# Rework of the final post-norm and residual tail of the second FFN: paired vector adds, gain scaling moved to the scalar engine, filler matmuls before the last norm sum

A Trainium2 kernel in raw Bass, reviewed for correctness before it was run.

## The reference

~~~python
import jax, jax.numpy as jnp
from jax import lax
import numpy as np
D_MODEL = 1024
BATCH = 1
SEQ = 512
DEPTH = 1
DEC_BATCH = 8
DEC_SEQ = 4
PAST_LEN = 4096
PAGE_SIZE = 128
H_A = 4
DV_A = D_MODEL // H_A
DK_A = DV_A // 2
CHUNK = 64
F_BIAS_LO = 3.0
F_BIAS_HI = 6.0
V_DIM = 128
H_B = D_MODEL // V_DIM
NOPE_DIM = 128
ROPE_DIM = 64
Q_LORA = 256
KV_LORA = 128
ROPE_THETA = 10000.0
Q_BLOCK = 128
SM_SCALE = (NOPE_DIM + ROPE_DIM) ** -0.5
D_FF = 2816
EPS = 1e-6
POOL_NUM = 5
POOL_DEN = 4
IN_SPLITS = (H_A * DK_A, H_A * DK_A, H_A * DV_A, H_A, H_A, H_A * DV_A, Q_LORA, KV_LORA, ROPE_DIM, D_MODEL, D_MODEL)
IN_COLS = 2 * H_A * DK_A + 2 * H_A * DV_A + 2 * H_A + Q_LORA + KV_LORA + ROPE_DIM + 2 * D_MODEL
kernel_name = "mlstm_mla_macaron_sandwich_step"
def rmsnorm(x, g):
    xf = x.astype(jnp.float32)
    y = xf * lax.rsqrt(jnp.mean(xf * xf, axis=-1, keepdims=True) + EPS)
    return (y * g.astype(jnp.float32)).astype(x.dtype)
def swiglu(x, w_gu, w_down):
    g, u = jnp.split(x @ w_gu, 2, axis=-1)
    return (jax.nn.silu(g) * u) @ w_down
def rope(x, pos):
    half = ROPE_DIM // 2
    inv_freq = ROPE_THETA ** (-jnp.arange(half, dtype=jnp.float32) / half)
    ang = pos.astype(jnp.float32)[:, None] * inv_freq[None, :]
    cos = jnp.cos(ang)[None, :, None, :]
    sin = jnp.sin(ang)[None, :, None, :]
    xf = x.astype(jnp.float32)
    x1, x2 = xf[..., :half], xf[..., half:]
    return jnp.concatenate([x1 * cos - x2 * sin, x2 * cos + x1 * sin], axis=-1).astype(x.dtype)
def mlstm_chunkwise(q, k, v, i_pre, logf, C0, n0, m0):
    B, T, H, _ = q.shape
    L = CHUNK if T % CHUNK == 0 else T
    nc = T // L
    def to_chunks(a):
        a = a.astype(jnp.float32).reshape((B, nc, L) + a.shape[2:])
        return jnp.moveaxis(a, (1, 3), (0, 2))
    causal = jnp.tril(jnp.ones((L, L), dtype=bool))
    def step(carry, inp):
        C, n, m = carry
        qc, kc, vc, ic, fc = inp
        b = jnp.cumsum(fc, axis=-1)
        D = b[..., :, None] - b[..., None, :] + ic[..., None, :]
        D = jnp.where(causal, D, -jnp.inf)
        m_inter = b + m[..., None]
        m_t = jnp.maximum(m_inter, jnp.max(D, axis=-1))
        w = jnp.exp(D - m_t[..., None])
        inter = jnp.exp(m_inter - m_t)
        s = jnp.einsum('bhtd,bhsd->bhts', qc, kc) * w
        num = jnp.einsum('bhts,bhsv->bhtv', s, vc) + inter[..., None] * jnp.einsum('bhvd,bhtd->bhtv', C, qc)
        den = jnp.sum(s, axis=-1) + inter * jnp.einsum('bhd,bhtd->bht', n, qc)
        h = num / jnp.maximum(jnp.abs(den), jnp.exp(-m_t))[..., None]
        bL = b[..., -1]
        g = bL[..., None] - b + ic
        m_new = jnp.maximum(bL + m, jnp.max(g, axis=-1))
        a = jnp.exp(g - m_new[..., None])
        decay = jnp.exp(bL + m - m_new)
        C_new = decay[..., None, None] * C + jnp.einsum('bhs,bhsv,bhsd->bhvd', a, vc, kc)
        n_new = decay[..., None] * n + jnp.einsum('bhs,bhsd->bhd', a, kc)
        return (C_new, n_new, m_new), h
    carry0 = (C0.astype(jnp.float32), n0.astype(jnp.float32), m0.astype(jnp.float32))
    (C, n, m), hs = lax.scan(step, carry0, (to_chunks(q), to_chunks(k), to_chunks(v), to_chunks(i_pre), to_chunks(logf)))
    hs = jnp.moveaxis(hs, (0, 2), (1, 3)).reshape(B, T, H, v.shape[-1])
    return hs.astype(v.dtype), (C, n, m)
def mla_scores(q_lat, q_rope, ckv, krope):
    s = jnp.einsum('bthc,bsc->bhts', q_lat, ckv) + jnp.einsum('bthr,bsr->bhts', q_rope, krope)
    return s.astype(jnp.float32) * SM_SCALE
def mla_prompt(q_lat, q_rope, ckv, krope):
    B, T, H, C = q_lat.shape
    nb = T // Q_BLOCK
    kpos = jnp.arange(T)
    def blk(i):
        start = i * Q_BLOCK
        ql = lax.dynamic_slice_in_dim(q_lat, start, Q_BLOCK, axis=1)
        qr = lax.dynamic_slice_in_dim(q_rope, start, Q_BLOCK, axis=1)
        s = mla_scores(ql, qr, ckv, krope)
        qpos = start + jnp.arange(Q_BLOCK)
        s = jnp.where(kpos[None, :] <= qpos[:, None], s, -jnp.inf)
        p = jax.nn.softmax(s, axis=-1).astype(ckv.dtype)
        return jnp.einsum('bhts,bsc->bthc', p, ckv)
    o = lax.map(blk, jnp.arange(nb))
    return jnp.moveaxis(o, 0, 1).reshape(B, T, H, C)
def mla_sample(q_lat, q_rope, ckv_past, kr_past, ckv_new, kr_new):
    T = q_lat.shape[1]
    P = ckv_past.shape[1]
    s_past = mla_scores(q_lat, q_rope, ckv_past, kr_past)
    s_new = mla_scores(q_lat, q_rope, ckv_new, kr_new)
    s_new = jnp.where(jnp.tril(jnp.ones((T, T), dtype=bool)), s_new, -jnp.inf)
    p = jax.nn.softmax(jnp.concatenate([s_past, s_new], axis=-1), axis=-1).astype(ckv_new.dtype)
    return jnp.einsum('bhts,bsc->bthc', p[..., :P], ckv_past) + jnp.einsum('bhts,bsc->bthc', p[..., P:], ckv_new)
def mixer(h, pos, C0, n0, m0, ckv_past, kr_past, lw):
    B, T, _ = h.shape
    proj = h @ lw['w_in']
    parts = []
    off = 0
    for width in IN_SPLITS:
        parts.append(proj[..., off:off + width])
        off += width
    qa, ka, va, ip, fp, oa, cq, ckv, kr, ga, gb = parts
    qa = qa.reshape(B, T, H_A, DK_A)
    ka = ka.reshape(B, T, H_A, DK_A) * (DK_A ** -0.5)
    va = va.reshape(B, T, H_A, DV_A)
    gates = jnp.concatenate([ip, fp], axis=-1).astype(jnp.float32) + lw['b_gates'].astype(jnp.float32)
    i_pre = gates[..., :H_A]
    logf = jax.nn.log_sigmoid(gates[..., H_A:])
    ha, (C, n, m) = mlstm_chunkwise(qa, ka, va, i_pre, logf, C0, n0, m0)
    ha = rmsnorm(ha, lw['norm_mlstm_h'].reshape(H_A, DV_A)).reshape(B, T, D_MODEL)
    y_a = jax.nn.sigmoid(oa) * ha
    cq = rmsnorm(cq, lw['norm_q_lat'])
    q = (cq @ lw['w_uq']).reshape(B, T, H_B, NOPE_DIM + ROPE_DIM)
    q_nope = q[..., :NOPE_DIM]
    q_rope = rope(q[..., NOPE_DIM:], pos)
    ckv = rmsnorm(ckv, lw['norm_kv_lat'])
    kr = rope(kr[:, :, None, :], pos)[:, :, 0, :]
    q_lat = jnp.einsum('bthd,chd->bthc', q_nope, lw['w_uk'])
    if ckv_past is None:
        o_lat = mla_prompt(q_lat, q_rope, ckv, kr)
    else:
        o_lat = mla_sample(q_lat, q_rope, ckv_past, kr_past, ckv, kr)
    y_b = jnp.einsum('bthc,chd->bthd', o_lat, lw['w_uv']).reshape(B, T, D_MODEL)
    merged = jax.nn.sigmoid(ga) * y_a + jax.nn.sigmoid(gb) * y_b
    return merged @ lw['w_out'], (ckv, kr, C, n, m)
def trunk_layer(x, pos, C0, n0, m0, ckv_past, kr_past, lw):
    f1 = swiglu(rmsnorm(x, lw['norm_ffn1_pre']), lw['w_ffn1_gu'], lw['w_ffn1_down'])
    x = x + 0.5 * rmsnorm(f1, lw['norm_ffn1_post'])
    mix, state = mixer(rmsnorm(x, lw['norm_mix_pre']), pos, C0, n0, m0, ckv_past, kr_past, lw)
    x = x + rmsnorm(mix, lw['norm_mix_post'])
    f2 = swiglu(rmsnorm(x, lw['norm_ffn2_pre']), lw['w_ffn2_gu'], lw['w_ffn2_down'])
    x = x + 0.5 * rmsnorm(f2, lw['norm_ffn2_post'])
    return x, state
def setup_inputs(seed: int = 0) -> dict:
    key = jax.random.key(seed)
    ks = jax.random.split(key, 40)
    n_pages = PAST_LEN // PAGE_SIZE
    n_pool = (DEC_BATCH * n_pages * POOL_NUM) // POOL_DEN
    def nrm(k, shape, scale):
        return jax.random.normal(k, shape, jnp.float32) * scale
    def gain(k, shape):
        return 1.0 + 0.05 * jax.random.normal(k, shape, jnp.float32)
    f_bias = jnp.linspace(F_BIAS_LO, F_BIAS_HI, H_A, dtype=jnp.float32)[None, :] + nrm(ks[30], (DEPTH, H_A), 0.1)
    i_bias = nrm(ks[31], (DEPTH, H_A), 0.1)
    page_table = jax.random.permutation(ks[7], n_pool)[: DEC_BATCH * n_pages].reshape(DEC_BATCH, n_pages).astype(jnp.int32)
    return {
        'x_prompt': nrm(ks[0], (BATCH, SEQ, D_MODEL), 1.0),
        'x_sample': nrm(ks[1], (DEC_BATCH, DEC_SEQ, D_MODEL), 1.0),
        'cache_kv_latent': nrm(ks[2], (DEPTH, n_pool, PAGE_SIZE, KV_LORA), 1.0),
        'cache_k_rope': nrm(ks[3], (DEPTH, n_pool, PAGE_SIZE, ROPE_DIM), 1.0),
        'state_mlstm_C': nrm(ks[4], (DEPTH, DEC_BATCH, H_A, DV_A, DK_A), 0.1),
        'state_mlstm_n': nrm(ks[5], (DEPTH, DEC_BATCH, H_A, DK_A), 0.5),
        'state_mlstm_m': nrm(ks[6], (DEPTH, DEC_BATCH, H_A), 1.0),
        'page_table': page_table,
        'norm_ffn1_pre': gain(ks[8], (DEPTH, D_MODEL)),
        'norm_ffn1_post': gain(ks[9], (DEPTH, D_MODEL)),
        'w_ffn1_gu': nrm(ks[10], (DEPTH, D_MODEL, 2 * D_FF), D_MODEL ** -0.5),
        'w_ffn1_down': nrm(ks[11], (DEPTH, D_FF, D_MODEL), D_FF ** -0.5),
        'norm_mix_pre': gain(ks[12], (DEPTH, D_MODEL)),
        'norm_mix_post': gain(ks[13], (DEPTH, D_MODEL)),
        'w_in': nrm(ks[14], (DEPTH, D_MODEL, IN_COLS), D_MODEL ** -0.5),
        'b_gates': jnp.concatenate([i_bias, f_bias], axis=-1),
        'w_uq': nrm(ks[15], (DEPTH, Q_LORA, H_B * (NOPE_DIM + ROPE_DIM)), Q_LORA ** -0.5),
        'norm_q_lat': gain(ks[16], (DEPTH, Q_LORA)),
        'norm_kv_lat': gain(ks[17], (DEPTH, KV_LORA)),
        'w_uk': nrm(ks[18], (DEPTH, KV_LORA, H_B, NOPE_DIM), KV_LORA ** -0.5),
        'w_uv': nrm(ks[19], (DEPTH, KV_LORA, H_B, V_DIM), KV_LORA ** -0.5),
        'norm_mlstm_h': gain(ks[20], (DEPTH, H_A * DV_A)),
        'w_out': nrm(ks[21], (DEPTH, D_MODEL, D_MODEL), D_MODEL ** -0.5),
        'norm_ffn2_pre': gain(ks[22], (DEPTH, D_MODEL)),
        'norm_ffn2_post': gain(ks[23], (DEPTH, D_MODEL)),
        'w_ffn2_gu': nrm(ks[24], (DEPTH, D_MODEL, 2 * D_FF), D_MODEL ** -0.5),
        'w_ffn2_down': nrm(ks[25], (DEPTH, D_FF, D_MODEL), D_FF ** -0.5),
    }
def reference(x_prompt, x_sample, cache_kv_latent, cache_k_rope, state_mlstm_C, state_mlstm_n, state_mlstm_m,
              page_table, norm_ffn1_pre, norm_ffn1_post, w_ffn1_gu, w_ffn1_down, norm_mix_pre, norm_mix_post,
              w_in, b_gates, w_uq, norm_q_lat, norm_kv_lat, w_uk, w_uv, norm_mlstm_h, w_out,
              norm_ffn2_pre, norm_ffn2_post, w_ffn2_gu, w_ffn2_down):
    B_p, T_p, _ = x_prompt.shape
    B_s, T_s, _ = x_sample.shape
    past_len = page_table.shape[1] * PAGE_SIZE
    pos_p = jnp.arange(T_p, dtype=jnp.int32)
    pos_s = past_len + jnp.arange(T_s, dtype=jnp.int32)
    zC = jnp.zeros((B_p, H_A, DV_A, DK_A), jnp.float32)
    zn = jnp.zeros((B_p, H_A, DK_A), jnp.float32)
    zm = jnp.zeros((B_p, H_A), jnp.float32)
    yp, ys = x_prompt, x_sample
    p_states, s_states = [], []
    for l in range(DEPTH):
        lw = dict(norm_ffn1_pre=norm_ffn1_pre[l], norm_ffn1_post=norm_ffn1_post[l], w_ffn1_gu=w_ffn1_gu[l],
                  w_ffn1_down=w_ffn1_down[l], norm_mix_pre=norm_mix_pre[l], norm_mix_post=norm_mix_post[l],
                  w_in=w_in[l], b_gates=b_gates[l], w_uq=w_uq[l], norm_q_lat=norm_q_lat[l],
                  norm_kv_lat=norm_kv_lat[l], w_uk=w_uk[l], w_uv=w_uv[l], norm_mlstm_h=norm_mlstm_h[l],
                  w_out=w_out[l], norm_ffn2_pre=norm_ffn2_pre[l], norm_ffn2_post=norm_ffn2_post[l],
                  w_ffn2_gu=w_ffn2_gu[l], w_ffn2_down=w_ffn2_down[l])
        yp, st_p = trunk_layer(yp, pos_p, zC, zn, zm, None, None, lw)
        p_states.append(st_p)
        ckv_past = cache_kv_latent[l][page_table].reshape(B_s, past_len, KV_LORA)
        kr_past = cache_k_rope[l][page_table].reshape(B_s, past_len, ROPE_DIM)
        ys, st_s = trunk_layer(ys, pos_s, state_mlstm_C[l], state_mlstm_n[l], state_mlstm_m[l], ckv_past, kr_past, lw)
        s_states.append(st_s)
    p_kv = jnp.stack([s[0] for s in p_states])
    p_kr = jnp.stack([s[1] for s in p_states])
    p_C = jnp.stack([s[2] for s in p_states])
    p_n = jnp.stack([s[3] for s in p_states])
    p_m = jnp.stack([s[4] for s in p_states])
    s_kv = jnp.stack([s[0] for s in s_states])
    s_kr = jnp.stack([s[1] for s in s_states])
    s_C = jnp.stack([s[2] for s in s_states])
    s_n = jnp.stack([s[3] for s in s_states])
    s_m = jnp.stack([s[4] for s in s_states])
    return (yp, ys, p_kv, p_kr, p_C, p_n, p_m, s_kv, s_kr, s_C, s_n, s_m)
_drawn_inputs = setup_inputs
def setup_inputs(seed=0):
    import zlib
    import numpy as np
    out = dict(_drawn_inputs(seed))
    spreads = {}
    factors = {'cache_k_rope': 3.214, 'norm_q_lat': 5.906, 'norm_ffn2_post': 3.678}
    for name, (base, spread) in spreads.items():
        noise = np.random.default_rng([zlib.crc32(name.encode()), seed]).standard_normal(out[name].shape)
        drawn = base * np.exp(spread * noise) if base else spread * noise
        out[name] = __import__('jax').numpy.asarray(drawn.astype(out[name].dtype))
    for name, factor in factors.items():
        out[name] = (out[name] * factor).astype(out[name].dtype)
    return out
~~~

## The kernel before

This version passed the check below.

Parts that the change does not touch are left out, as marked.

~~~python
from contextlib import ExitStack
import concourse.bass as bass
from concourse import mybir
F32 = mybir.dt.float32
F32R = mybir.dt.float32r
I32 = mybir.dt.int32
ACT = mybir.ActivationFunctionType
ALU = mybir.AluOpType
AX = mybir.AxisListType
P = 128
D = 1024
KD = D // P
SEQ = 512
NB, TS = 8, 4
NS = NB * TS
T = SEQ + NS
HT = T // 2
FF = 2816
KF = FF // P
HA, DK, DV = 4, 128, 256
HB = 8
ROPE = 64
PAST, PAGE = 4096, 128
NPG = PAST // PAGE
NG = NB // 4
NCH = NPG // 4
PGW = PAGE + ROPE + PAGE
EPS = 1e-6
SM = float(128 + ROPE) ** -0.5
DKS = float(DK) ** -0.5
NEG = -1e30
NT = SEQ // P
HT_T = HB * TS
SBUF_START, SBUF_END = 16512, 229344
UNIT = 11 * P
NC = 10
NP = KF - NC // 2
QW = KD // 2 * P
KC = KF - KD
STAGE = {}
# ... lines 41 to 46 left out
ORDER = list(STAGE)
UNITS = _u
V_F1PRE, V_F1POST, V_MPRE, V_MPOST, V_F2PRE, V_F2POST, V_HN = (8 * i for i in range(7))
V_CQ, V_CKV, V_BI, V_BF = 56, 58, 59, 60
NV = 61
K_ID, K_PERM, K_MT, K_MQ, K_COS, K_SIN, K_BM, K_SMQ, K_SEL, K_SMT, K_OH = (
    0, 128, 256, 384, 512, 512 + T, 512 + 2 * T, 768 + 2 * T, 832 + 2 * T, 1344 + 2 * T, 1376 + 2 * T)
NK = K_OH + NB
PER = NCH + 1
NSEQ = NG * PER
def step_of(c):
    return c + 1 + c // NCH
IN_KIND = (["ckv", "key", "cq0", "cq1"] + ["o", "ga"] * KD + ["gb"] * KD + ["q", "k", "v0", "v1"] * HA)
IN_COLUMNS = ([0, 1, 2, 3] + list(range(20, 44)) + [n for h in range(HA) for n in (4 + h, 8 + h, 12 + 2 * h, 13 + 2 * h)])
IN_N = len(IN_KIND)
FIRST_GATE, FIRST_HEAD = 4, 4 + 3 * KD
UNIT_MM, HALF_MM = 6 * KD, 3 * KD
GATE_AT = {}
# ... lines 65 to 89 left out
def layer(nc, xT, w_gu1, w_dn1, w_in, w_out, w_gu2, w_dn2, w_pair, w_uv, vecs_d, consts_d, c0, m0_d, pages_d,
          key_t, lat, yT, ckv_out, kr_out, pC_out, pm_out, sC_out, sm_out):
    x_mid = nc.dram_tensor("x_mid", (P, KD, T), F32, kind="Internal").ap()
    g_mid = nc.dram_tensor("g_mid", (2 * KD, P, T), F32, kind="Internal").ap()
    weights = {"gu1": w_gu1, "dn1": w_dn1, "in": w_in, "out": w_out, "gu2": w_gu2, "dn2": w_dn2}
    with ExitStack() as ctx:
        def sem(name):
            return ctx.enter_context(nc.semaphore(name))
# ... lines 98 to 110 left out
        RAW_AT = cursor[0]
        raw = put("w_raw", [P, 2, UNIT])
        raw_r, raw_f = at("w_raw_r", [P, 2 * UNIT], RAW_AT, F32R), at("w_raw_f", [P, 2 * UNIT], RAW_AT)
        W_HI_AT = cursor[0]
        whi = put("w_hi", [P, 2, UNIT], F32R)
        W_LO_AT = cursor[0]
        wlo = put("w_lo", [P, 2, UNIT], F32R)
        w_pair1 = [at(f"w_pair1{i}", [P, 2 * QW], b + size([P, UNIT])) for i, b in enumerate((W_HI_AT, W_LO_AT))]
        GT_AT = cursor[0]
        gt = put("gt", [P, 2, T])
        SG_AT = cursor[0]
        sg = put("sg", [P, 2, T])
        w3hi, w3lo = at("w3_hi", [P, KD * P], SG_AT, F32R), at("w3_lo", [P, KD * P], GT_AT, F32R)
        SQ_AT = cursor[0]
# ... lines 125 to 127 left out
        RT_AT = cursor[0]
# ... lines 129 to 138 left out
        X_AT = cursor[0]
        xhi = put("x_hi", [P, KD, T], F32R)
        XL_AT = cursor[0]
# ... lines 142 to 146 left out
        Z_AT = cursor[0]
        x = put("x", [P, KD, T])
        x_r = at("x_r", [P, KD, T], Z_AT, F32R)
        H_AT = cursor[0]
# ... lines 151 to 160 left out
        PG_END = cursor[0]
# ... lines 162 to 164 left out
        OL_AT = cursor[0]
        olat = put("olat", [P, HB, T])
        W_AT = cursor[0]
# ... lines 168 to 187 left out
        OA_AT = cursor[0]
# ... lines 189 to 237 left out
        acc = [ctx.enter_context(nc.psum_tensor(f"acc{i}", [P, 2, 512], F32)) for i in range(3)]
        A = Ring([ctx.enter_context(nc.psum_tensor(f"bank_a{i}", [P, 512], F32)) for i in range(2)])
        V = Ring([acc[2][:, i, :] for i in range(2)])
# ... lines 241 to 262 left out
            A.plan([f"bm{h}", f"bs{h}", f"kt{h}", f"kts{h}"]
                   + (updates + [f"hs{h}"] if h < HA - 1 else [f"hs{h}"] + updates))
            ys = [[], [0, 1], [2, 3], [4, 5, 6, 7]][h]
            def y_names(k):
                return [f"y{k}0", f"y{k}1"] if k in ys else []
            updates = [f"u{h}{r}" for r in (0, 1, 4, 5)]
            V.plan([f"s{h}{j}" for j in range(NT)] + [f"ss{h}"] + y_names(4) + [f"cm{h}"] + [f"n{h}{i}" for i in range(NT)]
                   + y_names(5) + [f"ns{h}", f"pc{h}"] + (updates if h < HA - 1 else [])
                   + y_names(0) + y_names(2) + y_names(6) + y_names(1) + y_names(3) + y_names(7)
                   + [f"h{h}0", f"h{h}1"] + (updates if h == HA - 1 else []))
        for norm in ("mpost", "f2pre", "f2post"):
            A.plan([norm + "0", norm + "1"])
        w_landed = [sem(f"w_landed{i}") for i in range(2)]
        w_hi, w_split, w_used = sem("w_hi"), sem("w_split"), sem("w_used")
        acc_read, raw_read = sem("acc_read"), sem("raw_read")
        a_ready, a_read = sem("a_ready"), sem("a_read")
        v_ready, v_read = sem("v_ready"), sem("v_read")
        vecs_landed, x_landed, c_landed = sem("vecs_landed"), [sem(f"x_landed{i}") for i in range(4)], sem("c_landed")
        setup = sem("setup")
        sq_written, sq_added, y_squared = sem("sq_written"), sem("sq_added"), sem("y_squared")
        y_half, half_squared, half_added, x_half = sem("y_half"), sem("half_squared"), sem("half_added"), sem("x_half")
        xhi_done, x_split, x_new = sem("xhi_done"), sem("x_split"), sem("x_new")
        x_spilled, x_back, x_out = sem("x_spilled"), sem("x_back"), sem("x_out")
        vchain, achain, pchain = sem("vchain"), sem("achain"), sem("pchain")
        g_act, h_full, h_hi_done, h_ready = sem("g_act"), sem("h_full"), sem("h_hi_done"), sem("h_ready")
        d_half, d_read = sem("d_half"), sem("d_read")
        tanh_done, gate_staged = sem("tanh_done"), sem("gate_staged")
        gate_out = [sem(f"gate_out{i}") for i in range(2)]
        vt_ready, vt_read = sem("vt_ready"), sem("vt_read")
        lat_sq, lat_ready, cq_ready = sem("lat_sq"), sem("lat_ready"), sem("cq_ready")
        kr_half, kr_ready = sem("kr_half"), sem("kr_ready")
        rows_clear, vtok_ones, qrope_clear = sem("rows_clear"), sem("vtok_ones"), sem("qrope_clear")
        row_abs, row_log, row_sums, row_exp = sem("row_abs"), sem("row_log"), sem("row_sums"), sem("row_exp")
        rtok_scaled, nmd_ready, e_ready, qpad_ready, akb_ready = (
            sem("rtok_scaled"), sem("nmd_ready"), sem("e_ready"), sem("qpad_ready"), sem("akb_ready"))
        ss_ready, rs_ready, hs_ready = sem("ss_ready"), sem("rs_ready"), sem("hs_ready")
        st_landed, st_out = sem("st_landed"), sem("st_out")
        small_out = sem("small_out")
        g1_landed, g2_landed, merged = ([sem(f"g1_landed{i}") for i in range(2)], [sem(f"g2_landed{i}") for i in range(2)],
                                        sem("merged"))
        pair_landed, qr_ready, qs_done = [sem(f"pair_landed{i}") for i in range(2)], sem("qr_ready"), sem("qs_done")
        mx_ready, ex_ready, inv_ready, pr_ready = sem("mx_ready"), sem("ex_ready"), sem("inv_ready"), sem("pr_ready")
        ptab_landed, ptab_bounded, wuv_landed = sem("ptab_landed"), sem("ptab_bounded"), sem("wuv_landed")
# ... lines 306 to 329 left out
        IN_U = STAGE["in"][0]
        PR_AT = [0, P, 3 * P, 6 * P]
        def o_filled(m):
            return m + 1 + (m >= PER)
        LOG_EXP, SILU = "natural_log_exp_and_others", "silu_and_others"
        WHOLE = [(k, slice(0, T)) for k in range(KD)]
        HALF = [slice(a * HT, (a + 1) * HT) for a in range(2)]
        PARTS = [(k, HALF[0]) for k in range(4)] + [(k, HALF[1]) for k in range(4)] + WHOLE[4:]
        STEPS = dict(f1pre=WHOLE, mpre=PARTS, f2pre=PARTS)
        X_SPLIT = dict(f1pre=0, mpre=8, out=20, f2pre=28)
        X_NEW = dict(mpre=0, f2pre=12, y=24)
        SQ = dict(f1pre=0, mpre=8, f2pre=20)
        SQ_ADDED = dict(f1pre=0, f1post=8, mpre=14, mpost=26, f2pre=32, f2post=44)
        Y_SQUARES = dict(f1post=0, mpost=6, f2post=12)
        BY_HALF = dict(f1post=(0, 2), mpost=(4, 2), f2post=(8, 2))
        Y_HALF = dict(mpost=0)
        POST = dict(mpre="f1post", f2pre="mpost")
        def f32(ap):
            return ap.bitcast(F32)
        def halves(ap):
            return ap.rearrange("p (a t) -> p a t", a=2)
        def one(ap, i):
# ... lines 352 to 419 left out
        GU_STAGE = dict(gu1=0, gu2=1)
        kept, quarter, part, gate_late = gt[:, 0, 0:HT], gt[:, 0, HT:T], gt[:, 1, 0:HT], gt[:, 1, HT:T]
        PRODUCT_OF_TILE = [1] * 2 + [2] * 4 + [3] * 4 + [4] * 4 + [5] * 2 + [6] * 2 + [7] * 4
        HALF_C = KC // 2
        DIRECT = list(range(HALF_C)) + list(range(KF // 2, KF // 2 + HALF_C))
        def hole(base, slot):
            return base + (slot * UNIT + KC // 2 * P) * 4
        XS_AT = Z_AT + size([P, KD // 2, T])
        BLOCK_AT = {A11: (hole(RAW_AT, 0), hole(RAW_AT, 1)), A12: (hole(W_HI_AT, 0), hole(W_HI_AT, 1)),
# ... lines 429 to 435 left out
        FIRST_K, SECOND_K = slice(HALF_C, KF // 2), slice(KF // 2 + HALF_C, KF)
        DN_STAGE = dict(dn1=0, dn2=1)
        DN_NORM = dict(dn1="f1post", dn2="f2post")
        NORMAL, LAST = [A11, S1, S2, A12, S4, S3, A22], [A11, S1, S2, S4, S3, A22, A12]
        HI_FIRST = [A11, A12, A22, S1, S2, S4, S3]
        TAKE_NORMAL = ["part", "y11", "y12", "pg", "tq", "y22", "y21"]
        TAKE_LAST = ["part", "pg", "y12", "y22", "tq", "y21", "y11"]
# ... lines 443 to 459 left out
        def _(sp):
# ... lines 461 to 467 left out
            def pair_units(name, s):
# ... lines 469 to 471 left out
                else:
                    sp.wait_ge(w_used, u0 + (NC if s else 3))
                for i in range(2):
                    out = w_pair1[i][:] if s % 2 else w_pair0[:, i, :]
                    sp.dma_start(out, weights[name][NC + 2 * s + i]).then_inc(pair_raw[s % 2], 16)
            def gate_stage(name):
# ... lines 478 to 480 left out
                else:
                    weight_units(name, 0, 4)
                    sp.wait_ge(x_new, X_NEW["y"])
                    sp.dma_start(x_mid, x[:]).then_inc(x_kept, 16)
                weight_units(name, 4, 2)
# ... lines 486 to 490 left out
            def down_stage(name, q):
# ... lines 492 to 509 left out
                sp.wait_ge(dn_used, used_of(q, 3, S3))
                sp.dma_start(x[:, KD // 2:KD, :], (x_mid if q else xT)[:, KD // 2:KD, :]).then_inc(x_again2, 16)
            def weight_stage(name, start=0):
                n = STAGE[name][1]
# ... lines 514 to 529 left out
            def in_unit(i):
                U = IN_U + i
# ... lines 532 to 535 left out
            def in_feed():
                for i in range(3, IN_N):
                    for n in range(UNIT_MM):
                        if n == 0:
                            in_unit(i + 2)
                        if n == HALF_MM and i - 1 in GATE_AT:
                            g = GATE_AT[i - 1]
                            sp.wait_ge(gate_staged, g + 1)
                            sp.dma_start(g_mid[g], sq[:, g % 2, :]).then_inc(gate_out[g % 2], 16)
                        yield
            feed = in_feed()
# ... lines 547 to 549 left out
            for i in range(2, 5):
                in_unit(i)
            sp.wait_ge(w_used, IN_U)
            sp.dma_start(consts[:], consts_d).then_inc(c_landed, 16)
            sp.dma_start(sml[0:4, 40:48], m0_d).then_inc(c_landed, 16)
            sp.dma_start(wp[:], w_pair[0]).then_inc(pair_landed[0], 16)
            sp.dma_start(wp_odd[:], w_pair[1]).then_inc(pair_landed[1], 16)
            sp.wait_ge(x_new, X_NEW["f2pre"])
            sp.dma_start(x_mid, x[:]).then_inc(x_spilled, 16)
            sp.wait_ge(w_used, IN_U + 3)
            sp.dma_start(ptab[:], pages_d).then_inc(ptab_landed, 16)
            dense(UNIT_MM)
            sp.wait_ge(ptab_bounded, 1)
            sp.wait_ge(x_spilled, 16)
            sp.wait_ge(x_split, X_SPLIT["out"])
            sp.wait_ge(sq_added, SQ_ADDED["mpost"])
            dense(24)
            key_pages(sp, 0, 0)
# ... lines 568 to 633 left out
                        load_gates(2, k)
                if h == HA - 1:
                    weight_units("out", 2, 2)
                sp.wait_ge(a_read, A.taken(f"u{h}{NB - 1}"))
                sp.dma_start(sC_out[h], st[:]).then_inc(st_out, 16)
                if h + 1 < HA:
                    sp.wait_ge(st_out, 16 * (h + 1))
                    sp.dma_start(st[:], c0[h + 1]).then_inc(st_landed, 16)
                    dense(36)
                    if h:
                        sp.wait_ge(merged, 2 * h)
                        load_gates(1, h + 1)
                        for k in (2 * h, 2 * h + 1):
                            load_gates(2, k)
                    dense(48)
            sp.dma_start(pC_out, pC[:]).then_inc(small_out, 16)
            weight_stage("out", 4)
            sp.wait_ge(x_split, X_SPLIT["f2pre"])
            sp.dma_start(x[:], x_mid).then_inc(x_back, 16)
            gate_stage("gu2")
            for j in range(2):
                sp.wait_ge(x_half, 4 * j + 4)
                sp.dma_start(yT[:, 4 * j:4 * j + 4, HALF[0]], x[:, 4 * j:4 * j + 4, HALF[0]]).then_inc(x_out, 16)
            for j in range(4):
                sp.wait_ge(x_new, X_NEW["y"] + 2 * j + 2)
                sp.dma_start(yT[:, 2 * j:2 * j + 2, HALF[1]], x[:, 2 * j:2 * j + 2, HALF[1]]).then_inc(x_out, 16)
            sp.wait_ge(x_out, 16 * 6)
            sp.wait_ge(small_out, 16 * 5)
        @block.tensor
        def _(pe):
            def bank_a(name, trip=0):
                if A.earlier(name, trip) is not None:
                    pe.wait_ge(a_read, A.earlier(name, trip))
                return A.bank(name)
            def bank_v(name, trip=0):
                if V.earlier(name, trip) is not None:
                    pe.wait_ge(v_read, V.earlier(name, trip))
                return V.bank(name)
            def unit(U, slot, G, pair, hi, lo, tiles, first, last, ready=None, ready_at=0):
                pe.wait_ge(w_split, U + 1)
                if first and (not isinstance(G, int) or G >= 2):
                    pe.wait_ge(acc_read, G - 1)
                for n, k in enumerate(tiles):
                    if ready is not None:
                        pe.wait_ge(ready, ready_at + n + 1)
                    for term, (w, v) in enumerate(((whi, hi), (whi, lo), (wlo, hi))):
                        for a in range(2):
                            ins = nc.tensor.matmul(acc[pair][:, a, 0:HT], w[:, slot, n * P:(n + 1) * P],
                                                   v[:, k, a * HT:(a + 1) * HT],
                                                   start=first and n == 0 and term == 0,
                                                   stop=last and n == len(tiles) - 1 and term == 2)
                ins.then_inc(w_used, 1)
            def sum_squares(norm):
                pe.wait_ge(sq_added, SQ_ADDED[norm] + len(STEPS[norm]))
                for a in range(2):
                    b = bank_a(f"{norm}{a}")
# ... lines 690 to 696 left out
            def last_by_half(norm, units, hi, lo):
                for a in range(2):
                    for m, (U, G, pair, tiles, first, last) in enumerate(units):
# ... lines 700 to 710 left out
                        if a:
                            ins.then_inc(w_used, 1)
                        elif last:
                            ins.then_inc(y_half, 1)
            def first_three(name, norm):
                U, G = STAGE[name][0], STAGE[name][3]
# ... lines 717 to 725 left out
                def step(j, s):
                    k, cols = steps[s]
                    hi, lo = tile_of(j, k)
                    for term, (w, v) in enumerate(((hi, xhi), (hi, xlo), (lo, xhi))):
                        for a in range(2):
# ... lines 731 to 734 left out
                            if k == KD - 1 and term == 2 and (a == 1 or name == "in"):
                                ins.then_inc(w_used if a else d_half, 1)
                def ready(s):
                    pe.wait_ge(x_split, X_SPLIT[norm] + s + 1)
# ... lines 739 to 799 left out
            def down(name):
# ... lines 801 to 817 left out
                def product(p, n):
# ... lines 819 to 821 left out
                    if n == A11:
                        if p:
                            pe.wait_ge(dn_kept, 2 * (4 * q + p))
                        else:
                            pe.wait_ge(gate_done, 2 * NP * (q + 1))
                            pe.wait_ge(part_taken, 5 * NP * (q + 1))
                    elif n == S2:
                        pe.wait_ge(dn_kept, 2 * (4 * q + p) + 1)
                    elif p and n in (S1, S3):
                        pe.wait_ge(dn_taken, taken_of(q, p - 1, "part" if n == S1 else "y22"))
# ... lines 832 to 841 left out
                for p in range(4):
# ... lines 843 to 845 left out
                    for i in range(2):
                        direct(4 * p + i, (0, 1), i == 0).then_inc(w_used, 1)
                    if p:
                        pe.wait_ge(dn_taken, taken_of(q, p - 1, "y21"))
                    for i in range(2):
                        ins = direct(4 * p + 2 + i, (0,) if last else (0, 1), i == 0)
                        if not last:
                            ins.then_inc(w_used, 1)
                    for n in (LAST if last else NORMAL):
                        product(p, n)
                pe.wait_ge(dn_taken, taken_of(q, 3, "y21"))
                direct(14, (1,), False).then_inc(w_used, 1)
                pe.wait_ge(dn_taken, taken_of(q, 3, "y11"))
                direct(15, (1,), False).then_inc(w_used, 1)
            def blocks(b, srcs):
                at_col = 0
# ... lines 862 to 872 left out
            def pair_products(name, norm):
# ... lines 874 to 885 left out
                for s in range(NP):
                    g = NP * q + s
                    X, Z, Y, W = (pair_banks(s)[i] for i in (0, 2, 1, 3))
# ... lines 889 to 1229 left out
            def first_outputs():
                U = STAGE["out"][0]
# ... lines 1232 to 1234 left out
                for k0, n in ((0, 4), (4, 2), (6, 2)):
                    for j, k in ([(j, k) for k in range(k0, k0 + n) for j in range(2)] if k0 == 0 else
# ... lines 1237 to 1239 left out
                        for term, (w, v) in enumerate(((whi, xhi), (whi, xlo), (wlo, xhi))):
                            for a in range(2):
# ... lines 1242 to 1244 left out
                                if k == KD - 1 and term == 2 and a:
                                    ins.then_inc(w_used, 1)
                                yield
            out_feed = first_outputs()
# ... lines 1249 to 1298 left out
                            dense(2 * fill)
                if h:
                    outputs(2 * h - 2 if not last else 6)
                if last:
                    ahead(8)
                dense(fill)
                if h:
                    outputs(2 * h - 1 if not last else 7)
                if last:
                    ahead(14)
                dense(2 * fill)
                head_out(h)
                dense(3 * fill)
            for r in range(4):
                head_update(HA - 1, r)
            ahead(2 * UNIT_MM)
            for r in range(4, NB):
                head_update(HA - 1, r)
            dense_stage("out", None)
            gate_stage("gu2", "f2pre")
            down("dn2")
            sum_half("f2post", 1)
        @block.scalar
        def _(act):
            own = [0]
            def link(ins):
                own[0] += 1
                ins.then_inc(achain, 1)
                act.wait_ge(achain, own[0])
            def hi_part(U, slot, tiles):
                act.wait_ge(w_landed[slot], (U // 2 if isinstance(U, int) else U[0]) * 16 + 16)
                if not isinstance(U, int) or U >= 2:
                    act.wait_ge(w_used, (U if isinstance(U, int) else U[1]) - 1)
                nc.scalar.activation(whi[:, slot, 0:tiles * P], raw[:, slot, 0:tiles * P], ACT.Copy)\
                    .then_inc(w_hi, 1)
            def hi_of_first(name, j):
                U = STAGE[name][0] + j
                act.wait_ge(w_landed[j % 2], U // 2 * 16 + 16)
                if j == 0:
                    if name == "in":
                        act.wait_ge(dn_used, used_of(0, 3, S2))
                    out = w3hi[:]
                elif j == 1:
# ... lines 1342 to 1344 left out
                else:
                    if U >= 4:
                        act.wait_ge(w_used, U - 3)
                    out = whi[:, j - 2, 0:KD * P]
                nc.scalar.activation(out, raw[:, j % 2, 0:KD * P], ACT.Copy).then_inc(w_hi, 1)
            def next_unit(name, i, j, n):
# ... lines 1351 to 1357 left out
                U = first + j + 1
# ... lines 1359 to 1364 left out
            def norm_in(norm, gain, second_half=None):
                name = dict(f1pre="gu1", mpre="in", f2pre="gu2")[norm]
                for s, (k, cols) in enumerate(STEPS[norm]):
                    if norm == "f1pre":
                        act.wait_ge(x_landed[k // 2], 16)
                    else:
                        act.wait_ge(x_new, X_NEW[norm] + s + 1)
                    nc.scalar.activation(xhi[:, k, cols], x[:, k, cols], ACT.Copy, scale=vecs[:, gain + k:gain + k + 1])\
                        .then_inc(xhi_done, 1)
                    n = SQ_ADDED[norm] + s
                    if n >= 2:
                        act.wait_ge(sq_added, n - 1)
                    nc.scalar.activation(sq[:, n % 2, cols], x[:, k, cols], ACT.Square).then_inc(sq_written, 1)
                    if s == 2 and second_half:
                        second_half()
# ... lines 1380 to 1382 left out
            def inverse_half(name, out, width, a):
                act.wait_ge(a_ready, A.filled(f"{name}{a}"))
                half = out[:, HALF[a]]
                link(nc.scalar.activation(half, A.bank(f"{name}{a}")[:, 0:HT], ACT.Ln, scale=1.0 / width, bias=eps[:]))
                nc.scalar.activation(half, half, ACT.Exp, scale=-0.5).then_inc(a_read, 1)
            def inverse_root(name, out, width):
                for a in range(2):
# ... lines 1390 to 1397 left out
                for a in range(2):
                    half = out[:, a * HT:(a + 1) * HT]
                    nc.scalar.activation(half, half, ACT.Exp, scale=-0.5).then_inc(a_read, 1)
            def pair_hi_part(name, s, n):
                u0, q = STAGE[name][0], GU_STAGE[name]
# ... lines 1403 to 1405 left out
                elif s == 1:
                    act.wait_ge(w_used, u0 + NC)
                elif n in (S4, A22):
                    act.wait_ge(w_used, u0 + NC - 1)
                else:
                    act.wait_ge(w_used, u0 + 3)
                    act.wait_ge(w_split, u0 + NC)
                if n == A11:
# ... lines 1414 to 1510 left out
            def take_y(y, i, m, U, n, slot):
                act.wait_ge(w_used, U + 1)
                src = acc[m % 2][:, :, 0:HT]
                act.wait_ge(sq_added, n - 1)
                nc.scalar.activation(halves(sq[:, slot, :]), src, ACT.Square).then_inc(y_squared, 1)
                nc.scalar.activation(halves(col(y, i)), src, ACT.Copy).then_inc(acc_read, 1)
            def take_half(norm, y, m, U, a):
                n = SQ_ADDED[norm] + m
                if a == 0:
                    act.wait_ge(y_half, Y_HALF[norm] + m - KD + BY_HALF[norm][1] + 1)
                else:
                    act.wait_ge(w_used, U + 1)
                src = acc[m % 2][:, a, 0:HT]
                act.wait_ge(sq_added, n - 1)
                nc.scalar.activation(sq[:, n % 2, HALF[a]], src, ACT.Square).then_inc(half_squared, 1)
                ins = nc.scalar.activation(y[:, m, HALF[a]], src, ACT.Copy)
                if a:
                    ins.then_inc(acc_read, 1)
            def square(norm, m):
                n = SQ_ADDED[norm] + m
                act.wait_ge(sq_added, n - 1)
                nc.scalar.activation(sq[:, n % 2, :], y_ffn[:, m, :], ACT.Square).then_inc(y_squared, 1)
            def square_half(norm, m, a):
                n = SQ_ADDED[norm] + m
                act.wait_ge(sq_added, n - 1)
                nc.scalar.activation(sq[:, n % 2, HALF[a]], y_ffn[:, m, HALF[a]], ACT.Square).then_inc(half_squared, 1)
            def down(name, norm):
                u0, q = STAGE[name][0], DN_STAGE[name]
# ... lines 1539 to 1650 left out
            for n, src in enumerate((ckvraw[:], cq[:, 0, :], cq[:, 1, :])):
                nc.scalar.activation(lsq[:, n, :], src, ACT.Square).then_inc(lat_sq, 1)
            dense(24)
            for name, out, width in (("lat", rt, P), ("latq", rpost, 2 * P)):
# ... lines 1655 to 1796 left out
            def head_keys(h):
# ... lines 1798 to 1807 left out
                nc.scalar.activation(ak[:, NT, :], A.bank(f"kts{h}")[:, 0:P], ACT.Copy,
                                     scale=rtok[:, NT, 64 + h:65 + h]).then_inc(a_read, 1)
            def head_decay(h, j):
                if h or j >= 2:
# ... lines 1812 to 1839 left out
            for h in range(HA):
# ... lines 1841 to 1855 left out
                if last:
                    act.wait_ge(w_used, STAGE["out"][0])
                    next_unit("out", 0, 0, KD)
                    for k in range(4):
# ... lines 1860 to 1870 left out
            for k in range(4, KD):
                split_merged(k)
            u0, n, _, g0, _ = STAGE["out"]
            nc.scalar.preload_act_table_set(LOG_EXP)
            for m in range(KD):
                if m != 1:
                    next_unit("out", m // 4, m % 4 if m else 1, n)
                if m == 0:
                    act.wait_ge(a_ready, A.filled(f"u{HA - 1}{NB - 1}"))
                if m < KD - 2:
                    n_ = SQ_ADDED["mpost"] + m
                    take_y(y_mix, m, m, u0 + m, n_, n_ % 2)
            act.wait_ge(st_out, 16 * HA)
            for m in (KD - 2, KD - 1):
                take_half("mpost", y_mix, m, u0 + m, 0)
            hi_of_first("gu2", 1)
            inverse_half("mpost", rpost, D, 0)
            take_half("mpost", y_mix, KD - 2, u0 + KD - 2, 1)
            norm_in("f2pre", V_F2PRE, lambda: take_half("mpost", y_mix, KD - 1, u0 + KD - 1, 1))
            gate_up("gu2", "f2pre")
            down("dn2", "f2post")
            take_half("f2post", y_ffn, KD - 1, UNITS - 1, 1)
            inverse_half("f2post", rpost, D, 1)
        @block.vector
        def _(dve):
            own = [0]
            def link(ins):
                own[0] += 1
                ins.then_inc(vchain, 1)
                dve.wait_ge(vchain, own[0])
            def loop_link(trip, per, k, ins):
                ins.then_inc(vchain, 1)
                dve.wait_ge(vchain, trip * per + (own[0] + k))
            def lo_part(U, slot, tiles):
                dve.wait_ge(w_hi, U + 1)
                nc.vector.tensor_tensor(wlo[:, slot, 0:tiles * P], raw[:, slot, 0:tiles * P],
                                        f32(whi[:, slot, 0:tiles * P]), ALU.subtract).then_inc(w_split, 1)
            def lo_of_first(name, j):
                dve.wait_ge(w_hi, STAGE[name][0] + j + 1)
                if j == 1:
                    for i in range(2):
                        part = slice(i * KD // 2 * P, (i + 1) * KD // 2 * P)
                        ins = nc.vector.tensor_tensor(w4lo[i][:], raw[:, 1, part], f32(w4hi[:, part]), ALU.subtract)
# ... lines 1914 to 1917 left out
            def take_raw(name, n):
                dve.wait_ge(w_used, STAGE[name][0] + 1)
                nc.vector.tensor_copy(halves(tmp[:]), acc[0 if name == "in" else 1][:, :, 0:HT]).then_inc(raw_read, 1)
                lo_of_first(name, 3)
                dve.wait_ge(raw_read, n)
# ... lines 1923 to 1934 left out
            def add_half(norm, m, a):
                first, n_ = BY_HALF[norm]
                n, at_ = SQ_ADDED[norm] + m, first + n_ * a + m - KD + n_
                dve.wait_ge(half_squared, at_ + 1)
                dve.wait_ge(sq_added, SQ_ADDED[norm] + KD - n_)
                if at_ > first:
                    dve.wait_ge(half_added, at_)
                nc.vector.tensor_tensor(accq[:, HALF[a]], accq[:, HALF[a]], sq[:, n % 2, HALF[a]], ALU.add)\
                    .then_inc(half_added, 1)
            def norm_in(norm, gain, fresh=None):
# ... lines 1945 to 1948 left out
                for s in range(len(steps) + 1):
                    if s < len(steps) and fresh is not None:
# ... lines 1951 to 1953 left out
                        if s:
                            dve.wait_ge(x_new, X_NEW[norm] + s)
                        link(nc.vector.scalar_tensor_tensor(out=tmp[:, cols], in0=y[:, k, cols], scalar=g[:, k:k + 1],
                                                            in1=rpost[:, cols], op0=ALU.mult, op1=ALU.mult))
                        nc.vector.tensor_tensor(x[:, k, cols], x[:, k, cols], tmp[:, cols], ALU.add).then_inc(x_new, 1)
                    if s:
                        k, cols = steps[s - 1]
# ... lines 1961 to 1968 left out
                        else:
                            dve.wait_ge(sq_added, n)
                            ins = nc.vector.tensor_tensor(accq[:, cols], accq[:, cols], sq[:, n % 2, cols], ALU.add)
                        ins.then_inc(sq_added, 1)
                    if fresh is None:
                        if s == 5:
# ... lines 1975 to 1986 left out
            def pair_sum(name, s, n):
# ... lines 1988 to 1990 left out
                if n == S1:
# ... lines 1992 to 1995 left out
                    elif s == 1:
                        dve.wait_ge(w_used, u0 + NC)
                    else:
                        dve.wait_ge(pair_split, 7 * (g - 1) + S1 + 1)
# ... lines 2000 to 2021 left out
            def x_forms(q, gain):
                if q:
                    dve.wait_ge(x_kept, 16)
                for k in range(KD):
                    nc.vector.scalar_tensor_tensor(out=x[:, k, :], in0=x[:, k, :], scalar=vecs[:, gain + k:gain + k + 1],
                                                   in1=rpre[:], op0=ALU.mult, op1=ALU.mult).then_inc(x_scaled, 1)
                    yield
                b11, b12 = x[:, 0:KD // 2, HALF[0]], x[:, 0:KD // 2, HALF[1]]
# ... lines 2030 to 2053 left out
            def gate_up(name, norm, gain):
# ... lines 2055 to 2060 left out
                def evict(u):
                    dve.wait_ge(w_used, u0 + u + 1)
                    if u % 2:
                        dve.wait_ge(h_full, KF * q + u // 2)
# ... lines 2065 to 2076 left out
                def take(s, n):
                    g = NP * q + s
                    X, Y, Z, W = pair_banks(s)
# ... lines 2080 to 2094 left out
                dve.wait_ge(a_read, A.taken(f"{norm}1"))
                dve.wait_ge(w_used, u0 + 3)
                for half, pair_ in ((0, 0), (1, 2)):
                    nc.vector.tensor_tensor(halves(gt[:, half, :]), acc[pair_][:, :, 0:HT], halves(rpre[:]), ALU.mult)\
                        .then_inc(acc_read, 1)
                nc.vector.tensor_tensor(tmp[:], tmp[:], rpre[:], ALU.mult).then_inc(acc_read, 1)
                product(0, 2)
                lo_part(u0 + 4, 0, KD)
# ... lines 2103 to 2357 left out
            Z, LOG, LF, B, M, MT = range(6)
# ... lines 2359 to 2709 left out
            for k in (6, 7):
                merge(k)
                split_merged(k)
            for r_ in range(4):
                head_update(HA - 1, r_)
            next_unit("out", 0, 1)
            for r_ in range(4, NB):
                head_update(HA - 1, r_)
            for m in range(KD):
                if m > 1:
                    next_unit("out", m // 4, m % 4)
                if m < KD - 2:
                    n_ = SQ_ADDED["mpost"] + m
                    sum_square(Y_SQUARES["mpost"] + m, n_, n_ % 2, m == 0)
            for m in (KD - 2, KD - 1):
                add_half("mpost", m, 0)
            dve.wait_ge(x_back, 16)
            norm_in("f2pre", V_F2PRE, (y_mix, vecs[:, V_MPOST:V_MPOST + 8]))
            gate_up("gu2", "f2pre", V_F2PRE)
            down("dn2", "f2post")
            dve.wait_ge(x_again, 32)
            dve.wait_ge(x_again2, 32)
            for a in range(2):
                dve.wait_ge(a_read, A.taken(f"f2post{a}"))
                for k in range(KD):
                    if k or a:
                        dve.wait_ge(x_half if k == 0 or a == 0 else x_new, KD if k == 0 else k if a == 0 else X_NEW["y"] + k)
                    link(nc.vector.scalar_tensor_tensor(out=tmp[:, HALF[a]], in0=y_ffn[:, k, HALF[a]],
                                                        scalar=vhalf[:, 8 + k:9 + k], in1=rpost[:, HALF[a]],
                                                        op0=ALU.mult, op1=ALU.mult))
                    nc.vector.tensor_tensor(x[:, k, HALF[a]], x[:, k, HALF[a]], tmp[:, HALF[a]], ALU.add)\
                        .then_inc(x_new if a else x_half, 1)
                    if a == 0 and k == KD - 3:
                        add_half("f2post", KD - 2, 1)
                        add_half("f2post", KD - 1, 1)
        @block.gpsimd
        def _(pool):
            nc.gpsimd.memset(eps[:], EPS)
            nc.gpsimd.memset(ones[:], 1.0).then_inc(setup, 1)
            pool.wait_ge(w_used, IN_U)
            nc.gpsimd.memset(rows[:], 0.0).then_inc(rows_clear, 1)
            pool.wait_ge(ptab_bounded, 1)
            pool.wait_ge(x_spilled, 16)
            pool.wait_ge(x_split, X_SPLIT["out"])
            pool.wait_ge(sq_added, SQ_ADDED["mpost"])
            for c in range(NG * NCH):
                for q in range(4):
                    latent_pages(pool, c, q)
            pool.wait_ge(o_read, o_filled(NSEQ - 1))
            nc.gpsimd.memset(ssr[:], 1.0).then_inc(pchain, 1)
            pool.wait_ge(pchain, 1)
            nc.gpsimd.memset(ssr[:, 3, :], -0.5).then_inc(pchain, 1)
            for b in range(2):
                ins = nc.gpsimd.memset(vtok[:, b, :, DV:DV + 1], 1.0)
            ins.then_inc(vtok_ones, 1)
            pool.wait_ge(pchain, 2)
            for h in range(HA):
# ... lines 2767 to 2772 left out
def constants():
# ... lines 2774 to 2783 left out
    pos = np.concatenate([np.arange(SEQ), PAST + np.tile(np.arange(TS), NB)]).astype(np.float32)
    ang = (freq[:, None] * pos[None, :]).astype(np.float32)
    k[:, K_COS:K_COS + T] = np.tile(np.cos(ang), (4, 1))
    k[:, K_SIN:K_SIN + T] = np.tile(np.concatenate([-np.sin(ang), np.sin(ang)]), (2, 1))
# ... lines 2788 to 2798 left out
def kernel(**inputs):
# ... lines 2800 to 2851 left out
    for name, v in feeds:
        v = np.ascontiguousarray(v)
        arrays[f"in_{name}"] = v
        args.append(nc.dram_tensor(f"in_{name}", v.shape, mybir.dt.from_np(v.dtype), kind="ExternalInput").ap())
    for name, shape in outs:
        args.append(nc.dram_tensor(f"out_{name}", shape, F32, kind="ExternalOutput").ap())
# ... lines 2858 to 2868 left out
~~~

## The change

The tail after the second down projection is shortened. For the second token half the scalar engine multiplies `y_ffn` by the halved gain while the norm sum is still pending, so the vector engine only has to multiply by `rpost`. Products go alternately into `tmp` and `rpre`, two feature tiles per buffer, and one add then updates two tiles of `x`, so an add no longer directly follows a product that it reads. Four small matmuls into a spare PSUM bank keep the tensor engine busy before the last sum of squares, and the wait for the second half of the reloaded `x` moves to its first use.

~~~diff
--- before.py
+++ after.py
@@ -280,8 +280,9 @@
         vecs_landed, x_landed, c_landed = sem("vecs_landed"), [sem(f"x_landed{i}") for i in range(4)], sem("c_landed")
         setup = sem("setup")
         sq_written, sq_added, y_squared = sem("sq_written"), sem("sq_added"), sem("y_squared")
         y_half, half_squared, half_added, x_half = sem("y_half"), sem("half_squared"), sem("half_added"), sem("x_half")
+        y_scaled, y_ready = sem("y_scaled"), sem("y_ready")
         xhi_done, x_split, x_new = sem("xhi_done"), sem("x_split"), sem("x_new")
         x_spilled, x_back, x_out = sem("x_spilled"), sem("x_back"), sem("x_out")
         vchain, achain, pchain = sem("vchain"), sem("achain"), sem("pchain")
         g_act, h_full, h_hi_done, h_ready = sem("g_act"), sem("h_full"), sem("h_hi_done"), sem("h_ready")
@@ -651,12 +652,12 @@
             sp.wait_ge(x_split, X_SPLIT["f2pre"])
             sp.dma_start(x[:], x_mid).then_inc(x_back, 16)
             gate_stage("gu2")
             for j in range(2):
-                sp.wait_ge(x_half, 4 * j + 4)
+                sp.wait_ge(x_half, 2 * j + 2)
                 sp.dma_start(yT[:, 4 * j:4 * j + 4, HALF[0]], x[:, 4 * j:4 * j + 4, HALF[0]]).then_inc(x_out, 16)
             for j in range(4):
-                sp.wait_ge(x_new, X_NEW["y"] + 2 * j + 2)
+                sp.wait_ge(x_new, X_NEW["y"] + j + 1)
                 sp.dma_start(yT[:, 2 * j:2 * j + 2, HALF[1]], x[:, 2 * j:2 * j + 2, HALF[1]]).then_inc(x_out, 16)
             sp.wait_ge(x_out, 16 * 6)
             sp.wait_ge(small_out, 16 * 5)
         @block.tensor
@@ -1316,8 +1317,11 @@
                 head_update(HA - 1, r)
             dense_stage("out", None)
             gate_stage("gu2", "f2pre")
             down("dn2")
+            pe.wait_ge(dn_kept, 2 * 4 * 2)
+            for _ in range(4):
+                nc.tensor.matmul(acc[2][:, 0, 0:P], ones[:], ones[:], start=True, stop=True)
             sum_half("f2post", 1)
         @block.scalar
         def _(act):
             own = [0]
@@ -1888,9 +1892,17 @@
             take_half("mpost", y_mix, KD - 2, u0 + KD - 2, 1)
             norm_in("f2pre", V_F2PRE, lambda: take_half("mpost", y_mix, KD - 1, u0 + KD - 1, 1))
             gate_up("gu2", "f2pre")
             down("dn2", "f2post")
-            take_half("f2post", y_ffn, KD - 1, UNITS - 1, 1)
+            for k in range(KD - 1):
+                y = y_ffn[:, k, HALF[1]]
+                nc.scalar.activation(y, y, ACT.Copy, scale=vhalf[:, 8 + k:9 + k]).then_inc(y_scaled, 1)
+            n_ = SQ_ADDED["f2post"] + KD - 1
+            act.wait_ge(w_used, UNITS)
+            act.wait_ge(sq_added, n_ - 1)
+            late_ = acc[(KD - 1) % 2][:, 1, 0:HT]
+            nc.scalar.activation(sq[:, n_ % 2, HALF[1]], late_, ACT.Square).then_inc(half_squared, 1)
+            nc.scalar.activation(y_ffn[:, KD - 1, HALF[1]], late_, ACT.Copy, scale=vhalf[:, 15:16]).then_inc(y_scaled, 1)
             inverse_half("f2post", rpost, D, 1)
         @block.vector
         def _(dve):
             own = [0]
@@ -2727,22 +2739,40 @@
             norm_in("f2pre", V_F2PRE, (y_mix, vecs[:, V_MPOST:V_MPOST + 8]))
             gate_up("gu2", "f2pre", V_F2PRE)
             down("dn2", "f2post")
             dve.wait_ge(x_again, 32)
-            dve.wait_ge(x_again2, 32)
+            places = tmp, rpre
+            def factor(a, k):
+                out, y = places[k // 2 % 2][:, HALF[k % 2]], y_ffn[:, k, HALF[a]]
+                if k % 2 == 0 and (a or k >= 4):
+                    done = KD // 2 * a + k // 2 - 1
+                    dve.wait_ge(x_half if done <= KD // 2 else x_new,
+                                done if done <= KD // 2 else X_NEW["y"] + done - KD // 2)
+                if a:
+                    dve.wait_ge(y_scaled, k + 1)
+                    ins = nc.vector.tensor_tensor(out, y, rpost[:, HALF[1]], ALU.mult)
+                else:
+                    ins = nc.vector.scalar_tensor_tensor(out=out, in0=y, scalar=vhalf[:, 8 + k:9 + k],
+                                                         in1=rpost[:, HALF[0]], op0=ALU.mult, op1=ALU.mult)
+                ins.then_inc(y_ready, 1)
+            def add_pair(a, j):
+                if a == 0 and j == 2:
+                    dve.wait_ge(x_again2, 32)
+                dve.wait_ge(y_ready, KD * a + 2 * j + 2)
+                both = x[:, 2 * j:2 * j + 2, HALF[a]]
+                nc.vector.tensor_tensor(both, both, halves(places[j % 2][:]), ALU.add).then_inc(x_new if a else x_half, 1)
             for a in range(2):
                 dve.wait_ge(a_read, A.taken(f"f2post{a}"))
-                for k in range(KD):
-                    if k or a:
-                        dve.wait_ge(x_half if k == 0 or a == 0 else x_new, KD if k == 0 else k if a == 0 else X_NEW["y"] + k)
-                    link(nc.vector.scalar_tensor_tensor(out=tmp[:, HALF[a]], in0=y_ffn[:, k, HALF[a]],
-                                                        scalar=vhalf[:, 8 + k:9 + k], in1=rpost[:, HALF[a]],
-                                                        op0=ALU.mult, op1=ALU.mult))
-                    nc.vector.tensor_tensor(x[:, k, HALF[a]], x[:, k, HALF[a]], tmp[:, HALF[a]], ALU.add)\
-                        .then_inc(x_new if a else x_half, 1)
-                    if a == 0 and k == KD - 3:
+                factor(a, 0)
+                factor(a, 1)
+                for j in range(1, KD // 2):
+                    factor(a, 2 * j)
+                    factor(a, 2 * j + 1)
+                    add_pair(a, j - 1)
+                    if a == 0 and j == KD // 2 - 1:
                         add_half("f2post", KD - 2, 1)
                         add_half("f2post", KD - 1, 1)
+                add_pair(a, KD // 2 - 1)
         @block.gpsimd
         def _(pool):
             nc.gpsimd.memset(eps[:], EPS)
             nc.gpsimd.memset(ones[:], 1.0).then_inc(setup, 1)
~~~

## The check

The check is the build for the chip, then a run in the instruction-level simulator with its race detector on. The run must end, and the outputs must be finite and agree with the reference within bounds. The ways it can end:

A. it passes
B. a data race: two accesses to the same memory (SBUF, PSUM or DRAM) that nothing orders, a PSUM bank conflict among them
C. a semaphore race: a wait that different increments can meet, or an increment or clear that is not ordered with a wait and can change what the wait sees
D. deadlock or hang: instructions wait on each other for ever, whether the build finds the cycle, the simulator stops, or the run times out
E. NaN or inf turns up in an output or on the way
F. wrong values: finite, but they differ from the reference by more than the check allows
G. a read of memory that was never written or still holds another tile's data, or an access out of bounds
H. the build refuses the kernel: no space, an operand or instruction that the hardware rules do not allow, or a check of the builder such as low-precision accumulation
I. the chip stops the program with an error

## The review, before the run

**`tmp` and `rpre` as two buffers.** `places[k // 2 % 2][:, HALF[k % 2]]` puts pair j in buffer j%2.
- A buffer is rewritten at even k, after `done = KD // 2 * a + k // 2 - 1` adds.
- For a=0, k=4 and 6 wait for `x_half` 1 and 2. For a=1, k=0 and 2 wait for `x_half` 3 and 4, and k=4 and 6 wait for `x_new` 25 and 26.
- Each value counts the add that last read that buffer, and that add is emitted earlier in program order. There is no self-deadlock.

**Product to add.** `y_ready` gains 8 per half. `add_pair` waits for `KD * a + 2 * j + 2`, which covers both its products. `halves(places[j % 2][:])` is [P, 2, 272], matching `x[:, 2*j:2*j+2, HALF[a]]`.

**Output DMAs.** `x_half` now ends at 4 and SP waits for 2 and 4, which are tiles 0–3 and 4–7. `x_new` runs 25..28 and SP waits for 24+j+1. Six DMAs still meet `16 * 6`.

**`x` reload.** The `x_again2` DMA fills tiles 4–7. Pairs 0 and 1 touch only tiles 0–3, and the wait precedes pair 2. That DMA depends on the tensor engine's S3 product, not on this loop.

**`rpre` reuse.** The visible readers of `rpre` are earlier vector instructions. Even if a down-projection operand shared its bytes, all products finish before the vector engine takes the last output tile, well before `factor(0, 2)`. The remaining `direct` work appears to use only the unit weights and h.

**In-place scaling of `y_ffn`, second half.**
- Tiles 0–6 must have been squared unscaled first. The square helpers are scalar-engine functions, and the old code after `down` squared only tile 7, so the other squares lie inside `down`.
- For tiles 0–5, the tile-7 square waits for `sq_added` 50, which passes only after their squares were added.
- Tile 6 rests on scalar program order, and probably on the `link` in the half-0 `inverse_half`, whose place in `down` is hidden. This place deserves the least trust: a detector strict about same-engine write-after-read could object if that square follows the link.
- Tile 7 is squared from PSUM and then copied with its scale, behind `w_used` UNITS.
- The vector engine waits for `y_scaled` k+1 before reading, and its a=0 pass reads only the other half.

**`vhalf` on a second engine.** It was already used for the first post-norm, so the scalar engine has met many later vector increments. Column 15 is the last of its 16.

**Filler matmuls.**
- `acc[2][:, 0, 0:P]` is a product bank or spare. `direct(15, (1,), False)` has already waited for `taken_of(q, 3, "y11")`, the final entry of TAKE_LAST.
- `dn_kept` must reach 16. A11 and S2 guards need two per p over eight trips; q=1 guards of 9 and 10 are reachable only if q=0 gave 8. So 16 is the finished count and every reader of the bank is done.
- The Trainium skill's PSUM page says engines collide per bank and quadrant. The last norm sums are planned on ring A, in other banks.
- `start=True` makes each write an overwrite, and nothing reads it. `ones` must already be [P, P] to sum over partitions into all rows.

**Removed increment.** The last `acc_read` is gone. Nothing visible after it waits on that semaphore.

**Deadlock.** The scalar tail waits for `w_used` UNITS and `sq_added` 50, neither of which needs the vector tail. `add_half(..., KD - 1, 1)` needs the scalar square, which is issued independently. The last tensor sum follows, then `inverse_half`, then the a=1 pass. The chain has no cycle.

**Numerics.** y·(0.5g)·rpost is the same product.

Chances: A 82%, B 8%, C 2%, D 3%, E 0.5%, F 2.5%, G 1%, H 0.8%, I 0.2%.

Forecast: A

## The result

The version passed the check. It also gave the right result on a Trainium2 chip.

## Which parts matter

Each of these was run through the same check:

- the change without its part at lines 655 to 658 (from `sp.wait_ge(x_half, 4 * j + 4)`) of the kernel before: deadlocked ("DeadlockException: Deadlock detected! / simulate(): machine quiescent with 5 timeline(s) still parked — deadlock: /   core 0 I-23017: parked on SemWait { wait: SyncWait { sync_type: semaphore, id: 97, ant_name: Some("barrier_Pool_Activation_PE_DVE_SP_release"), wait_mode: sem_ge_imm, wait_value: Some(1), wait_reg: None }, receive_overhead_ns: 4 }")
- the change without its part at lines 1892 to 1892 (from `take_half("f2post", y_ffn, KD - 1, UNITS - 1, 1)`) of the kernel before: deadlocked ("DeadlockException: Deadlock detected! / simulate(): machine quiescent with 7 timeline(s) still parked — deadlock: /   core 0 I-21097: parked on SemWait { wait: SyncWait { sync_type: semaphore, id: 125, ant_name: Some("y_scaled"), wait_mode: sem_ge_imm, wait_value: Some(1), wait_reg: None }, receive_overhead_ns: 7 }")
- the change without its part at lines 2731 to 2745 (from `dve.wait_ge(x_again2, 32)`) of the kernel before: failed with a data race ("RaceCondition: Single-core race (core 0) / WRITE(x_78) without proper synchronization with prior op READ(x_78) that updates x_out to 16, but this WRITE only waited on x_out >= 0. The prior op is SDMA packets on HWDGE queue of SP (qSPDynamicHW) engines 0,1,2,3,4,5,6,7,8,9,10,11,12,13,14,15 (#525 on engine 0). / Prior Instruction I-2478 :  SP DMACopy wait:S[x_half]>=2 out=[dt.float32@out_yT_set:[[4352, 128], [544, 4], [1, 272]]] in=[dt.float32@x_78_set:[[4352, 128], [544, 4], [1, 272]]] queue=qSPDynamicHW mode=Copy oob_is_err=True cce_op=AluOpType.bypass s")

## Why

**The count unit changed in three places together.** One increment of `x_half` or `x_new` used to mean one tile of `x`. It now means two, because `add_pair` writes `x[:, 2 * j:2 * j + 2, HALF[a]]` with a single increment.
- `x_half` ends at 4 and `x_new` at 24 + 4 = 28.
- SP waits for `2 * j + 2`, which is 2 and 4 (tiles 0–3, then 4–7), and for 25 to 28.

Two partial runs decide this point.
- **Old SP waits kept.** In SP's stream, the waits after `gate_stage("gu2")` ask for `x_half` 4, then 8. In the vector stream, the final loop is the only producer shown and stops at 4. By that count SP holds at 8, and the run deadlocked. The printed line names another timeline, parked on the barrier release.
- **Old vector loop kept.** The DMA waiting for `x_half` 2 reads four tiles, but two single-tile adds already satisfy it. Tiles 2 and 3 are still to be written. The detector reported a write to `x_78` against exactly that read.

**Scaled `y_ffn`.** The vector engine does `dve.wait_ge(y_scaled, k + 1)` before each half-1 product.
- With the old `take_half` kept, the scalar stream runs that call and `inverse_half` and never increments `y_scaled`. The vector stream, past its `a_read` wait, then stops at `factor(1, 0)`. The tool shows the wait on `y_scaled` for 1.
- The gain must follow the square, or the norm would be taken of scaled data. Tile 7 is squared from PSUM (`late_`) before its scaled copy. The wait `act.wait_ge(sq_added, n_ - 1)` comes after the scaling of tiles 0–6 in the scalar stream, so it does not hold that scaling back. The squares of tiles 0–6 lie earlier in the scalar stream, in `down`, which is mostly left out. The clean run shows no race or wrong value there.
- Leaving `vhalf` in the half-1 vector product as well would apply the gain twice (not run to an output: the partial run with the old loop stopped at the race).

**Two scratch buffers.** Pair j uses `places[j % 2]`.
- Before reuse, `factor` waits for the add that last read the buffer: `x_half` 1 and 2 in half 0; `x_half` 3 and 4, then `x_new` 25 and 26, in half 1.
- Writing `done < KD // 2` would turn the wait for `x_half` 4 into one for `x_new` 24, already reached, and leave no wait between the last half-0 add and the rewrite of `rpre` (not run).
- `dve.wait_ge(y_ready, KD * a + 2 * j + 2)` covers both products of a pair.

**The moved reload wait.** `add_pair(0, 2)` is the first access to tiles 4–7 in this loop, and `dve.wait_ge(x_again2, 32)` stands before it.

**Filler matmuls.** They write `acc[2][:, 0, 0:P]`, after the last `direct` products in the tensor stream and behind `pe.wait_ge(dn_kept, 2 * 4 * 2)`. The last norm sums are planned on ring A, in other banks. The run ended, so 16 is reached, and the detector found no conflict. The increments of `dn_kept` are in lines left out.

**Not settled.** Whether the filler or the pairing saves time is not shown. Nor is it shown which lines protect the squares of tiles 0–6 from the in-place scaling.

## On a chip

The result states that this version gave the right result on a Trainium2 chip, so correctness there is not left open for the case run. The check counts a PSUM bank conflict among its data races, and none was reported; the Trainium skill's PSUM page says the hardware neither stalls nor arbitrates such a collision. Nothing shown says whether the filler matmuls or the pairing shorten the run on the chip.

## The review in hindsight

The forecast was right. The deciding step was recounting producers and consumers in the new unit: "`x_half` now ends at 4 and SP waits for 2 and 4, which are tiles 0–3 and 4–7." The partial runs with the old SP waits and with the old vector loop fail on those numbers, one by deadlock and one by a race. The step on `y_scaled` ("The vector engine waits for `y_scaled` k+1 before reading") is confirmed by the third.

The place named as least trusted, tile 6's square before its in-place scaling, held. The review said that this rests on scalar program order and probably on code whose place in `down` is hidden; the run does not show which.

Two arguments were looser than their wording. For tiles 0–5 the review leaned on the wait for `sq_added` 50 before tile 7's square, but that wait follows their scaling in the scalar stream and so does not order it. "So 16 is the finished count and every reader of the bank is done" extrapolates from earlier guards. The last visible kind of guard, S2 at p = 3 and q = 1, asks only for 15, so the sixteenth increment was inferred. The run ending shows that 16 is reached; the absence of a reported conflict supports the rest.

## What to carry to other kernels

When one increment comes to stand for more data than before, recount every wait on that semaphore in every engine: the same mismatch gave a deadlock with the old waits and a race with the old producer. When work moves to another engine behind a new semaphore, check that the increments and the waits arrive together; with the producer left out, the consumer parked at the first wait. For each reuse of a scratch buffer, write out the count that the last reader gives and compare it with the wait.
